# A change to a kernel

A Trainium2 kernel in Tile. Each change is traced through the code before it is run; then its result is given, and at the end why.

## The inputs

From the reference program:

~~~python
D_MODEL = 1024
BATCH = 1
SEQ = 512
DEPTH = 1
GRID_W = 64
CTX_LEN = 256
N_MOD = 6
EPS = 1e-6
NEG_INF = -1e30
D_MIX = D_MODEL
NA_HEAD_DIM = 64
D_NA = D_MIX // 2
NA_HEADS = D_NA // NA_HEAD_DIM
NA_WIN_H = 8
NA_WIN_W = 16
RPB_H = 2 * NA_WIN_H - 1
RPB_W = 2 * NA_WIN_W - 1
D_HY = D_MIX // 4
HY_ORDER = 2
HY_SHORT = 3
HY_EMB = 33
HY_FILT = 64
HY_FAST_DECAY = 0.3
HY_SLOW_DECAY = 1.5
HY_TARGET = 1e-2
D_CF = D_MIX - D_NA - D_HY
CF_KERNEL = 31
D_IN = 3 * D_NA + (HY_ORDER + 1) * D_HY + 2 * D_CF
N_EXPERTS = 16
EC_CAPACITY = 2
EXPERT_FF = 2 * D_MODEL
kernel_name = 'hybrid_na_hyena_conformer_ecmoe_dit'
~~~

The reference program's inputs, by name, type and shape:

~~~text
x: float32 [1, 512, 1024]
c: float32 [1, 1024]
ctx: float32 [1, 256, 1024]
c_ctx: float32 [1024]
w_mod: float32 [1, 1024, 6144]
b_mod: float32 [1, 6144]
norm1_g: float32 [1, 1024]
norm2_g: float32 [1, 1024]
w_in: float32 [1, 1024, 2816]
na_rpb: float32 [1, 8, 15, 31]
hy_short_w: float32 [1, 3, 768]
hy_short_b: float32 [1, 768]
hy_filt_w1: float32 [1, 33, 64]
hy_filt_b1: float32 [1, 64]
hy_filt_freq: float32 [1, 64]
hy_filt_w2: float32 [1, 64, 64]
hy_filt_b2: float32 [1, 64]
hy_filt_w3: float32 [1, 64, 1024]
hy_bias_d: float32 [1, 2, 256]
cf_dw_w: float32 [1, 31, 256]
cf_dw_b: float32 [1, 256]
cf_ln_g: float32 [1, 256]
cf_ln_b: float32 [1, 256]
w_out: float32 [1, 1024, 1024]
router_w: float32 [1, 1024, 16]
expert_w1: float32 [1, 16, 1024, 2048]
expert_w3: float32 [1, 16, 1024, 2048]
expert_w2: float32 [1, 16, 2048, 1024]
final_norm_g: float32 [1024]
~~~

## The kernel

This version passes the check below. Parts that the changes do not touch are left out, as marked.

~~~python
import math
from collections import deque
from contextlib import ExitStack
import concourse.bass as bass
import concourse.tile as tile
from concourse import mybir
from concourse._compat import with_exitstack
FT = mybir.dt.float32
FR = mybir.dt.float32r
I32 = mybir.dt.int32
U32 = mybir.dt.uint32
AF = mybir.ActivationFunctionType
OP = mybir.AluOpType
AX = mybir.AxisListType
PSUM = bass.MemoryType.PSUM
D = 1024
S = 512
NCTX = 256
E = 16
CAP = 64
FF = 2048
EPS = 1e-6
NU = 21
RPBW = 63
# ... lines 25 to 33 left out
for _name, _w in (("id", 128), ("mask", 96)):
    C1[_name] = slice(_n, _n + _w)
    _n += _w
C1N = _n
KB = [0, 8, 24, 32]
TYPE = [0, 1, 1, 2]
OFF = [15, 7, -1]
@with_exitstack
def hybrid_kernel(ctx: ExitStack, tc: tile.TileContext, a, out: bass.AP):
    nc = tc.nc
    small = ctx.enter_context(tc.tile_pool(name="small", bufs=1))
    big = ctx.enter_context(tc.tile_pool(name="big", bufs=NU))
    work = ctx.enter_context(tc.tile_pool(name="work", bufs=9))
    psum = ctx.enter_context(tc.tile_pool(name="psum", bufs=2, space=PSUM))
# ... lines 48 to 50 left out
    def U(name, dt=FT):
        used[0] += 1
        assert used[0] <= NU, name
        return big.tile([128, 2048], dt, name=name, tag="U")
    loads = deque()
    def pump(keep=0):
        while loads and loads[0] is not None and used[0] < NU - keep and len(ready) < limit[0]:
            loads.popleft()()
    def free(k=1, keep=0):
        used[0] -= k
        pump(keep)
    def free_only(k=1):
        used[0] -= k
    def psA(name="psA"):
        return psum.tile([128, 512], FT, name=name, tag="A", bufs=4)
    def psT(name="psT"):
        return psum.tile([128, 512], FT, name=name, tag="T", bufs=2)
    def psY(name="psY"):
        return psum.tile([128, 512], FT, name=name, tag="Y", bufs=2)
    def W(name="w", dt=FT):
        return work.tile([128, 514], dt, name=name, tag="w")[:, 0:512]
    mm = nc.tensor.matmul
    alt = [0]
    def copy(out_, in_):
        alt[0] ^= 1
        if alt[0]:
            nc.scalar.activation(out_, in_, AF.Copy)
        else:
            nc.vector.tensor_copy(out_, in_)
    p1 = small.tile([128, P1N], FT, name="p1")
    nc.scalar.dma_start(p1, a["p1"])
    c1 = small.tile([128, C1N], FT, name="c1")
    nc.scalar.dma_start(c1, a["c1"])
    ident = c1[:, C1["id"]]
    bmod = small.tile([32, 512], FT, name="bmod", tag="s2")
    nc.scalar.dma_start(bmod, a["bmod"])
    eps = small.tile([128, 1], FT, name="eps")
    nc.vector.memset(eps, EPS)
    ones = small.tile([128, 128], FT, name="ones")
    nc.vector.memset(ones, 1.0 / 256.0)
    g1bc = small.tile([128, D], FT, name="g1bc")
    A1 = small.tile([128, 2, 8], FT, name="A1")
    B1 = small.tile([128, 2, 8], FT, name="B1")
    A2 = small.tile([128, 8], FT, name="A2")
    B2 = small.tile([128, 8], FT, name="B2")
    rwA = small.tile([128, 8, 32], FT, name="rwA")
    nc.vector.memset(rwA, 0.0)
    rsum = small.tile([128, 16], FT, name="rsum")
# ... lines 99 to 102 left out
    rwB = small.tile([128, 16], FT, name="rwB")
    def small_t(name, n, dt=FT, bufs=4):
        return work.tile([128, n], dt, name=name, tag=name, bufs=bufs)
    def rsqrt_mean(dst, ss, n):
        v = small_t("rv", n)
        t = small_t("rt", n)
        y = small_t("ry", n, I32)
        nc.vector.tensor_scalar(v, ss, 1.0 / D, EPS, op0=OP.mult, op1=OP.add)
# ... lines 111 to 121 left out
    def load(key, src, view=lambda t: t):
        def go():
            t = U("ld")
            nc.sync.dma_start(view(t), src)
            ready[key] = t
        loads.append(go)
    def take(key):
        while key not in ready:
            assert loads and used[0] < NU, key
            go = loads.popleft()
            if go is not None:
                go()
        return ready.pop(key)
    def load_x(tag, i):
        def go():
            t = U("ld")
            nc.sync.dma_start(t.rearrange("p (b d) -> p b d", b=2), x[:, 2 * i:2 * i + 2])
            ready[tag, i] = t
        loads.append(go)
    v512 = lambda t: t.rearrange("p (k n) -> p k n", n=512)
    def load_dz():
        t = U("ld")
        nc.sync.dma_start(t[0:33, 1024:1536], a["zt"])
        nc.sync.dma_start(t[0:1, 1536:2048], a["drow"])
        nc.sync.dma_start(t[:, :1024].rearrange("p (j n) -> p j n", n=256),
                          a["decay"].rearrange("(j p) n -> p j n", p=128))
        ready["dz"] = t
    loads.append(load_dz)
    load_x("x", 0)
    def load_w3():
        t = U("ld")
        nc.sync.dma_start(t[0:64, :1024], a["fw3"])
        nc.sync.dma_start(t[64:128, :1024], a["fw3"])
        ready["fw3"] = t
    loads.append(load_w3)
    load_x("x", 1)
    def load_wm(g, k):
        c0 = 512 * ADA_C0[g]
        if g < 2:
            load(("wm", g, k), a["w_mod"][k * 128:(k + 1) * 128, c0:c0 + 2048])
        else:
            load(("wm", g, k), a["w_mod"][k * 256:(k + 1) * 256, c0:c0 + 1024].rearrange("(k p) n -> p k n", p=128),
                 lambda t: t.rearrange("p (k n) -> p k n", n=1024))
    ADA_C0 = [0, 4, 8, 10]
    def load_win(c, u):
        n, c0 = CH[c]
        w_in = a["w_in"][:, c0:c0 + n]
        kk = 2048 // n
        load(("win", c, u), w_in[u * kk * 128:(u + 1) * kk * 128].rearrange("(k p) n -> p k n", p=128),
             lambda t: t.rearrange("p (k n) -> p k n", n=n))
    CH = {"cf": (512, 2304), "hy0": (512, 1536), "hy1": (256, 2048), "q": (512, 0), "k": (512, 512), "v": (512, 1024)}
    for k in range(8):
        load_wm(0, k)
        if k == 3:
            load("dft", a["dft"].rearrange("(j p) f -> p j f", p=128), v512)
    load_win("cf", 0)
    load_win("cf", 1)
    load_wm(1, 0)
    load_win("hy1", 0)
    for k in range(1, 8):
        load_wm(1, k)
        if k == 3:
            load_win("hy0", 0)
        if k == 5:
            load("wf", a["wf"].rearrange("(j p) m f -> p j (m f)", p=128), lambda t: t.rearrange("p (j n) -> p j n", n=1024))
    load_win("hy0", 1)
    load("wi", a["wi"].rearrange("(j p) m t -> p j (m t)", p=128), v512)
    for k in range(4):
        load_wm(2, k)
    load("ctx", a["ctx"].rearrange("(j p) d -> p j d", p=128), lambda t: t.rearrange("p (k n) -> p k n", n=1024))
    for c in "qvk":
        if c != "q":
            loads.append(None)
        load_win(c, 0)
        load_win(c, 1)
    loads.append(None)
    for n in range(2):
        for u in range(2):
            load(("wo", n, u), a["w_out"][u * 512:(u + 1) * 512, n * 512:(n + 1) * 512].rearrange("(k p) n -> p k n", p=128),
                 v512)
    load_x("xr", 0)
    load_x("xr", 1)
    for e in range(E):
        for k in range(8):
            load(("w1", e, k), a["w1"][e, k * 128:(k + 1) * 128, :])
            load(("w3", e, k), a["w3"][e, k * 128:(k + 1) * 128, :])
        if e == 0:
            for k in range(4):
                load_wm(3, k)
        for j in range(8):
            load(("w2", e, j), a["w2"][e, j * 256:(j + 1) * 256].rearrange("(k p) n -> p k n", p=128),
                 lambda t: t.rearrange("p (k n) -> p k n", n=1024))
    def norm_rows(src, n, dst, ss, name):
        for i in range(n):
            nc.scalar.activation(dst[i], src[i], AF.Square, accum_out=ss[:, i:i + 1])
        rs = small.tile([128, n], FT, name=name)
        rsqrt_mean(rs, ss[:, :n], n)
        for i in range(n):
            nc.vector.tensor_scalar(dst[i], src[i], rs[:, i:i + 1], None, op0=OP.mult)
    xa = [take(("x", 0)), take(("x", 1))]
    ss = small.tile([128, 4], FT, name="ssx")
    xn = [U("xn0"), U("xn1")]
    pump(8)
    half = lambda t, i: t[:, i * D:(i + 1) * D]
    norm_rows([half(xa[b // 2], b % 2) for b in range(4)], 4, [half(xn[b // 2], b % 2) for b in range(4)], ss, "rsx")
    free_only(2)
    hr = [U("hr0"), U("hr1")]
    def transpose_rows(src, n, dst, ncol):
        for i in range(n):
            for k4 in range(2):
                p = psT("pT")
                for k in range(4):
                    nc.tensor.transpose(p[:, k * 128:(k + 1) * 128],
                                        src[i][:, (4 * k4 + k) * 128:(4 * k4 + k + 1) * 128], ident)
                copy(dst(k4, i), p.rearrange("p (k n) -> p k n", n=128) if n == 2 else
                     p.rearrange("p (k r c) -> p k r c", r=2, c=64))
    transpose_rows([half(xn[b // 2], b % 2) for b in range(4)], 4,
                   lambda k4, b: v512(hr[k4]).rearrange("p k (c r) -> p k r c", r=8)[:, :, 2 * b:2 * b + 2], 512)
    free_only(2)
    sc2 = small.tile([128, 2, 8], FT, name="sc2")
    nc.scalar.activation(sc2.rearrange("p v k -> p (v k)"), p1[:, 0:16], AF.Silu)
    SC = small.tile([128, 8, 32], FT, name="SC")
    nc.vector.tensor_copy(SC.rearrange("p k (v n) -> p v k n", v=2),
                          sc2[:, :, :, None].to_broadcast([128, 2, 8, 16]))
    dz = take("dz")
    fw3 = take("fw3")
    decay = dz[:, :1024].rearrange("p (j n) -> p j n", n=256)
    fb1, ffr, fb2 = (p1[:, P1["fb"].start + i:P1["fb"].start + i + 1] for i in range(3))
    TWO_PI = 2 * math.pi
    C_HI = 6.28125
    C_MID = float(int((TWO_PI - C_HI) * 2 ** 21)) / 2 ** 21
    C_LO = TWO_PI - C_HI - C_MID
    MAGIC = 12582912.0
    def filt_layer(dst, w, rhs, b):
        m = dst.shape[0]
        ps = psA("pF")
        mm(ps[0:m], w, rhs, start=True, stop=True)
        arg = W("arg")[0:m]
# ... lines 260 to 276 left out
    nc.scalar.activation(fw3s[:, 0:1024], fw3[:, 0:1024], AF.Copy)
    nc.gpsimd.tensor_sub(fw3s[:, 1024:2048], fw3[:, 0:1024], fw3s[:, 0:1024].bitcast(FT))
    free_only(1)
    hf = [U("hf0"), U("hf1")]
    hfv = [half(hf[j // 2], j % 2) for j in range(4)]
    def filt_out():
        for j in range(4):
            for n in range(2):
                ps = psA("pF")
                for q in range(2):
                    mm(ps, h2s[:, j * 128:(j + 1) * 128], fw3s[:, q * 1024 + n * 512:q * 1024 + (n + 1) * 512],
# ... lines 288 to 292 left out
        nc.vector.tensor_add(hfv[0][0:1, 0:512], hfv[0][0:1, 0:512], dz[0:1, 1536:2048])
        free_only(3)
        sm = U("sm")
        df = U("df")
        for j in range(4):
            nc.vector.tensor_add(v512(sm)[:, j], hfv[j][:, 0:512], hfv[j][:, 512:1024])
            nc.vector.tensor_sub(v512(df)[:, j], hfv[j][:, 512:1024], hfv[j][:, 0:512])
        free_only(2)
        return sm, df
    K = []
    def spectrum(sm, df):
        dft = v512(take("dft"))
        K.extend([U("K0"), U("K1")])
        for f in range(2):
            for ri, rhs in enumerate((sm, df)):
                pe, po = psA("pK"), psA("pK")
                for j in range(4):
                    c = ri * 256 + f * 128
                    mm(pe if j < 2 else po, dft[:, j, c:c + 128], v512(rhs)[:, j], start=(j % 2 == 0), stop=(j % 2 == 1))
                od = W("od")
                nc.scalar.activation(od, po, AF.Copy)
                nc.vector.tensor_add(v512(K[0])[:, 2 * f + ri], pe, od)
                nc.vector.tensor_sub(v512(K[1])[:, 2 * f + ri], pe, od)
        free_only(3)
    def adaln(g):
        ncol, c0 = ADA[g]
        ps = psY("pM")
        j0 = 2 if g == 3 else 0
        per = 2048 // (512 * ncol)
        for k in range(8):
            if k % per == 0:
                w = take(("wm", g, k // per)).rearrange("p (k j n) -> p k j n", k=per, n=512)
            for j in range(ncol):
                q = 32 * (j0 + j)
                mm(ps[q:q + 32], SC[:, k, :], w[:, k % per, j], start=(k == 0), stop=False)
            if k % per == per - 1:
                free_only(1)
                pump(ADA_KEEP[g])
                yield
        for j in range(ncol):
            q = 32 * (j0 + j)
            mm(ps[q:q + 32], ident[0:32, c0 + j:c0 + j + 1].to_broadcast([32, 32]), bmod, start=False, stop=True)
        row = W("mrow")
        pr = slice(32 * j0, 32 * (j0 + ncol))
        nc.scalar.activation(row[pr], ps[pr], AF.Copy)
        yield
        def bcast(dst, i, m):
            q = psY("pB")
            for j, r in enumerate(i):
                mm(q[m * j:m * j + m], ident[pr, r:r + 1].to_broadcast([32 * ncol, m]), row[pr], start=True, stop=True)
            copy(dst, q)
# ... lines 344 to 350 left out
        mT = work.tile([128, 4, 8], FT, name="mT", tag="mT", bufs=2)
# ... lines 352 to 354 left out
        def ab(dst, j, v, gain):
            d = dst.rearrange("p (j b) -> p j b", j=2)
            if gain is None:
                nc.vector.tensor_copy(d, m4[:, j:j + 2, v])
            else:
                nc.vector.scalar_tensor_tensor(d, m4[:, j:j + 2, v], 1.0, gain.rearrange("p (j b) -> p j b", j=2),
                                               op0=OP.add, op1=OP.mult)
# ... lines 362 to 378 left out
    ADA_KEEP = [6, 5, 5, 3]
    ADA = [(4, 0), (4, 4), (2, 8), (2, 10)]
    sm, df = filt_out()
    for _ in adaln(0):
        pass
    def modulate_split(src, n, v, name):
        nu = (8 * n) // 2048
        hi = [U(name + "h", FR) for _ in range(nu)]
        lo = [U(name + "l", FR) for _ in range(nu)]
        per = 2048 // n
        at = lambda t, k: t[k // per].rearrange("p (k n) -> p k n", n=n)[:, k % per]
        for k in range(8):
            nc.vector.tensor_scalar(src(k), src(k), A1[:, v, k:k + 1], B1[:, v, k:k + 1], op0=OP.mult, op1=OP.add)
            nc.scalar.activation(at(hi, k), src(k), AF.Copy)
            nc.vector.tensor_sub(at(lo, k), src(k), at(hi, k).bitcast(FT))
        return (lambda k: at(hi, k)), (lambda k: at(lo, k))
    hh, hl = modulate_split(lambda k: v512(hr[k // 4])[:, k % 4], 512, 0, "h")
    free_only(2)
    spectrum(sm, df)
    pump(6)
    def split(raw, keep):
        hi = U("wh", FR)
        lo = U("wl", FR)
        for i in range(4):
            s = slice(i * 512, (i + 1) * 512)
            nc.scalar.activation(hi[:, s], raw[:, s], AF.Copy)
            nc.gpsimd.tensor_sub(lo[:, s], raw[:, s], hi[:, s].bitcast(FT))
        free(1, keep)
        return hi, lo
    def mm3(ps, l, r, start, stop):
        mm(ps, l[0], r[0], start=start, stop=False)
        mm(ps, l[0], r[1], start=False, stop=False)
        mm(ps, l[1], r[0], start=False, stop=stop)
    mixh, mixl = {}, {}
    def mix_alloc(i):
        mixh[i] = U(f"mixh{i}", FR)
        mixl[i] = U(f"mixl{i}", FR)
    def mix_store(i, k, src):
        h = v512(mixh[i])[:, k]
        nc.scalar.activation(h, src, AF.Copy)
        nc.vector.tensor_sub(v512(mixl[i])[:, k], src, h.bitcast(FT))
    glu = U("glu")
    ycv = U("ycv")
    glt = [glu[:, i * 1024:i * 1024 + 542] for i in range(2)]
    yc = [v512(ycv)[:, i] for i in range(2)]
    tr = lambda t: t.rearrange("p (r c) -> p c r", r=8)
    cr = lambda t: t.rearrange("p (c r) -> p c r", r=8)
# ... lines 426 to 430 left out
    def evac_cf(m, ps):
        if m >= 2:
            sig[m - 2] = W("sig")
            nc.scalar.activation(sig[m - 2], ps, AF.Sigmoid)
        else:
            nc.vector.tensor_mul(tr(glt[m][:, 15:527]), cr(ps), cr(sig[m]))
    def conv_cf():
        for i in range(2):
            nc.vector.tensor_scalar(yc[i], glt[i][:, 0:512], cw[:, i, 0:1],
                                    p1[:, P1["cb"].start + i:P1["cb"].start + i + 1], op0=OP.mult, op1=OP.add)
            for j in range(1, 31):
                nc.vector.scalar_tensor_tensor(yc[i], glt[i][:, j:j + 512], cw[:, i, j:j + 1], yc[i],
                                               op0=OP.mult, op1=OP.add)
                if j % 2 == 0:
                    yield
    def ln_cf():
        ps = psY("pL")
# ... lines 448 to 450 left out
        for i in range(2):
            nc.vector.tensor_sub(yc[i], yc[i], ps)
            sq.append(W("sq"))
            nc.scalar.activation(sq[i], yc[i], AF.Square)
        yield
        ps = psY("pL")
        for i in range(2):
# ... lines 458 to 460 left out
        nc.scalar.activation(sd, ps, AF.Sqrt, bias=eps)
        nc.vector.reciprocal(rs, sd)
        for i in range(2):
# ... lines 464 to 467 left out
            mix_store(1, 2 + i, yc[i])
        free_only(2)
        yield
    sw = p1[:, P1["sw"]].rearrange("p (i k) -> p i k", i=6)
    hx = [None, None, None]
    def evac_hy(i, ps):
# ... lines 474 to 477 left out
        u = work.tile([128, 514], FT, name="u", tag="w")
        nc.vector.memset(u[:, 0:1], 0.0)
        nc.vector.memset(u[:, 513:514], 0.0)
        nc.scalar.activation(tr(u[:, 1:513]), cr(ps), AF.Copy)
        d = v512(hx[0])[:, i] if i < 4 else v512(hx[1])[:, i - 4]
        nc.vector.tensor_scalar(d, u[:, 1:513], sw[:, i, 1:2], p1[:, P1["sb"].start + i:P1["sb"].start + i + 1],
                                op0=OP.mult, op1=OP.add)
        nc.vector.scalar_tensor_tensor(d, u[:, 0:512], sw[:, i, 0:1], d, op0=OP.mult, op1=OP.add)
        nc.vector.scalar_tensor_tensor(d, u[:, 2:514], sw[:, i, 2:3], d, op0=OP.mult, op1=OP.add)
    def hyena():
        wf = take("wf").rearrange("p (j m f) -> p j m f", j=2, m=2)
        wi = take("wi").rearrange("p (j m t) -> p j m t", j=4, m=2)
        hz = v512(hx[1])
        zT = hx[1][:, 1024:2048].rearrange("p (m j c) -> p m j c", m=2, j=2)
        for o in range(2):
# ... lines 493 to 495 left out
            for i in range(2):
# ... lines 497 to 500 left out
                fold.append(f)
            yield
            for m in range(2):
                p = psT("pT")
# ... lines 505 to 508 left out
                copy(zT[:, m], p.rearrange("p (j c) -> p j c", j=2))
            yield
            Y = U("Y")
            Yv = Y.rearrange("p (f m c) -> p f m c", f=4, m=2)
            Kv = [k_.rearrange("p (f r o c) -> p f r o c", f=2, r=2, o=2)[:, :, :, o] for k_ in K]
            for f in range(4):
# ... lines 515 to 521 left out
                nc.vector.tensor_mul(tb, ps, Kv[f // 2][:, f % 2, 1:2].to_broadcast([128, 2, 256]))
                nc.gpsimd.tensor_sub(Yv[:, f, 0], ta[:, 0], tb[:, 1])
                nc.gpsimd.tensor_add(Yv[:, f, 1], ta[:, 1], tb[:, 0])
                yield
            yield
            for i in range(2):
                ps = psY("pH").rearrange("p (m t) -> p m t", m=2)
# ... lines 529 to 535 left out
                nc.vector.tensor_sub(cv[:, 511:255:-1], ps[:, 0], ym[:, 0:256])
                gate = v512(hx[0])[:, 2 * o + i]
                if o == 0:
                    nc.vector.tensor_mul(hz[:, i], cv, gate)
                else:
                    nc.vector.tensor_mul(cv, cv, gate)
                    mix_store(1, i, cv)
                yield
            free_only(1)
        free_only(6)
        pump(PKEEP[0])
    Q, KK, kv = [], [], {}
    HALF = [slice(0, 64), slice(64, 128)]
    def evac_q(m, ps):
        if m % 2 == 0:
            Q.append(U("Q", FR))
        for s in range(2):
            r, o = HALF[s], HALF[1 - s]
            c = slice((2 * (m % 2) + s) * 512, (2 * (m % 2) + s + 1) * 512)
            nc.scalar.activation(Q[-1][r, c], ps[r], AF.Copy, scale=-0.125)
            nc.vector.scalar_tensor_tensor(Q[-1][o, c], ps[r], -0.125, Q[-1][r, c].bitcast(FT), op0=OP.mult, op1=OP.subtract)
    def dup_k(hi, lo, ps):
        for s in range(2):
            r, o = HALF[s], HALF[1 - s]
            nc.scalar.activation(hi[s][r], ps[r], AF.Copy)
            nc.scalar.activation(hi[s][o], ps[r], AF.Copy)
            nc.vector.tensor_sub(lo[r], ps[r], hi[s][r].bitcast(FT))
    def evac_k(m, ps):
        t = KK[m]
        dup_k([t[:, 0:512], t[:, 512:1024]], t[:, 1024:1536], ps)
    def evac_v(b, ps):
        if b == 0:
            kv["v"] = U("v")
        copy(v512(kv["v"])[:, b], ps)
    PKEEP = [11]
    def project(c, ntile, evac, order=None, ctx_part=None, keep=0):
        n, _ = CH[c]
        pss = {}
        nu = 2 if n == 512 else 1
        kk = 8 // nu
        parts = []
        for u in range(nu):
            raw = take(("win", c, u))
            hi, lo = split(raw, keep)
            vw = lambda t: t.rearrange("p (k n) -> p k n", n=n)
            hi, lo = vw(hi), vw(lo)
            parts.append((hi, lo))
            for m in (order or range(ntile)):
                if u == 0:
                    pss[m] = psA("pP")
                for k in range(kk):
                    kg = u * kk + k
                    s = slice(m * 128, (m + 1) * 128)
                    st, sp = kg == 0, kg == 7
                    if c == "v":
                        mm3(pss[m], (hh(kg)[:, s], hl(kg)[:, s]), (hi[:, k], lo[:, k]), st, sp)
                    else:
                        mm3(pss[m], (hi[:, k, s], lo[:, k, s]), (hh(kg), hl(kg)), st, sp)
                if u == nu - 1:
                    evac(m, pss.pop(m))
                yield
            if ctx_part is None:
                free(2, keep)
        if ctx_part is not None:
            yield from ctx_part(parts)
            free(2 * nu, keep)
    def drive(main, *bg):
        bg = [b for b in bg if b is not None]
        for _ in main:
            for b in list(bg):
                if next(b, "end") == "end":
                    bg.remove(b)
        return bg
    def finish(*gens):
        for g in gens:
            for _ in g:
                pass
    ada1 = adaln(1)
    rest = drive(project("cf", 4, evac_cf, order=[2, 3, 0, 1], keep=5), ada1)
    conv = conv_cf()
    finish(ada1)
    ada2 = adaln(2)
    drive(project("hy1", 2, lambda m, ps: evac_hy(m + 4, ps), keep=5), ada2)
    hyg = hyena()
    drive(project("hy0", 4, evac_hy, keep=5), ada2, hyg)
    finish(ada2)
    def ctx_prep():
        cx = take("ctx")
        rows = [half(cx, i) for i in range(2)]
        cn = U("cn")
        cnr = [half(cn, i) for i in range(2)]
        ssc = small.tile([128, 2], FT, name="ssc")
        norm_rows(rows, 2, cnr, ssc, "rsc")
        free_only(1)
        yield
        hcr = U("hcr")
        v256 = hcr.rearrange("p (k n) -> p k n", n=256)
        transpose_rows(cnr, 2, lambda k4, i: v256[:, 4 * k4:4 * k4 + 4, 128 * i:128 * i + 128], 256)
        free_only(1)
        yield
        kv["hc"] = modulate_split(lambda k: v256[:, k], 256, 1, "hc")
        free_only(1)
        yield
    ctxp = ctx_prep()
    drive(project("q", 4, evac_q, keep=6), ctxp, hyg, hyg)
    finish(ctxp, hyg)
    def ctx_k(parts):
        ch, cl = kv["hc"]
        KK.extend([U("KK", FR) for _ in range(4)])
        kv["kcl"] = U("kcl", FR)[:, 0:1024].rearrange("p (m n) -> p m n", n=256)
        for m2 in range(2):
            ps = psA("pC").rearrange("p (m n) -> p m n", n=256)
            for mi in range(2):
                m = 2 * m2 + mi
                s = slice(m * 128, (m + 1) * 128)
                for kg in range(8):
                    hi, lo = parts[kg // 4]
                    mm3(ps[:, mi], (hi[:, kg % 4, s], lo[:, kg % 4, s]), (ch(kg), cl(kg)), kg == 0, kg == 7)
                t = KK[m]
                dup_k([t[:, 1536:1792], t[:, 1792:2048]], kv["kcl"][:, m], ps[:, mi])
    def ctx_v(parts):
        ch, cl = kv["hc"]
        for j in range(2):
            ps = psA("pC")
            s = slice(j * 128, (j + 1) * 128)
            for kg in range(8):
                hi, lo = parts[kg // 4]
                mm3(ps, (ch(kg)[:, s], cl(kg)[:, s]), (hi[:, kg % 4], lo[:, kg % 4]), kg == 0, kg == 7)
                if kg == 3:
                    yield
            copy(vc[:, j], ps)
            yield
    vc = U("vc")[:, 0:1024].rearrange("p (m n) -> p m n", n=512)
    drive(project("v", 4, evac_v, ctx_part=ctx_v, keep=6), conv, conv, conv)
    finish(conv)
    finish(ln_cf())
    vblk = lambda c: vv[:, c // 16] if c % 16 == 0 else vo[:, c // 16]
    mask = c1[:, C1["mask"]].rearrange("p (t n) -> p t n", t=3)
    rp = a["rpb"]
    TM = {}
    def build_tm(hp):
        TM[hp] = U("tm").rearrange("p (n w) -> p n w", w=256)
        nc.gpsimd.memset(TM[hp][:, 6], 0.0)
        for s in range(2):
            g = W("g")[:, 0:8 * RPBW]
            src = bass.AP(tensor=rp.tensor, offset=rp.offset + (2 * hp + s) * 15 * RPBW,
                          ap=[[1, 16], [RPBW, 8], [1, 7 * RPBW + 48]])
            nc.gpsimd.dma_start(g[:, 0:7 * RPBW + 48], src)
            gv = g.rearrange("p (r w) -> p w r", w=RPBW)
            for t in range(3):
                nc.gpsimd.tensor_sub(TM[hp][:, 2 * t + s].rearrange("p (j r) -> p j r", r=8),
                                     mask[:, t, :, None].to_broadcast([128, 32, 8]),
                                     gv[:, 46 - OFF[t]:(14 - OFF[t] if OFF[t] < 15 else None):-1, ::-1])
    parts = []
    for u in range(2):
        parts.append([t.rearrange("p (k n) -> p k n", n=512) for t in split(take(("win", "k", u)), 5)])
    ctx_k(parts)
    free_only(2)
    build_tm(0)
    for m in range(4):
        ps = psA("pP")
        s = slice(m * 128, (m + 1) * 128)
        for k in range(8):
            hi, lo = parts[k // 4]
            mm3(ps, (hi[:, k % 4, s], lo[:, k % 4, s]), (hh(k), hl(k)), k == 0, k == 7)
        evac_k(m, ps)
    loads.popleft()
    free(8, 5)
    vodd = U("vodd")
    vv = v512(kv["v"])
    vo = v512(vodd)
    for i in range(3):
        nc.gpsimd.dma_start(vo[0:64, i], vv[64:128, i])
        nc.gpsimd.dma_start(vo[64:128, i], vv[0:64, i + 1])
    mix_alloc(0)
    xr = []
    wov = {}
    def load_wo(n, u):
        hi, lo = split(take(("wo", n, u)), 6)
        wov[n, u] = (v512(hi), v512(lo))
    xblk = lambda b: xr[b // 2][:, (b % 2) * D:(b % 2 + 1) * D]
    tok = small.tile([128, 4], FT, name="tok")
    nc.gpsimd.iota(tok, pattern=[[128, 4]], base=0, channel_multiplier=1, allow_small_or_imprecise_dtypes=True)
    aff2 = small.tile([16, 256], FT, name="aff2")
    ssq = small.tile([128, 4, 2], FT, name="ssq")
    affT = small.tile([16, 512], FT, name="affT")
    rsT = small.tile([128, 4], FT, name="rsT")
    def scores(hp, b, s):
        r = HALF[s]
        qt, kk = Q[hp // 2], KK[hp]
        q0 = (2 * (hp % 2) + s) * 512 + 128 * b
        q = qt[:, q0:q0 + 128]
        k0 = 8 * KB[b]
        ps = psA("pS")
        mm(ps[:, 0:256], q, kk[:, s * 512 + k0:s * 512 + k0 + 256], start=True, stop=False)
        mm(ps[:, 0:256], q[r], kk[r, 1024 + k0:1024 + k0 + 256], start=False, stop=True)
        mm(ps[:, 256:512], q, kk[:, 1536 + 256 * s:1792 + 256 * s], start=True, stop=False)
        mm(ps[:, 256:512], q[r], kv["kcl"][r, hp], start=False, stop=True)
        p = W("P")
        i = 2 * TYPE[b] + s
        m2 = small_t("m2", 4, bufs=6)
        nc.vector.tensor_tensor_reduce(out=p.rearrange("p (a n) -> p a n", a=2), in0=ps.rearrange("p (a n) -> p a n", a=2),
                                       in1=TM[hp][:, i:7:6 - i], scale=1.0, scalar=3e38,
                                       op0=OP.add, op1=OP.min, accum_out=m2[:, 0:1])
        nc.scalar.activation(p, p, AF.Exp, scale=-1.0, bias=m2[:, 0:1], accum_out=m2[:, 1:2])
        nc.vector.reciprocal(m2[:, 2:3], m2[:, 1:2])
        nc.vector.tensor_scalar(p, p, m2[:, 2:3], None, op0=OP.mult)
        return p
    def ptrans(p):
        t = psT("pT")
        for i in range(4):
            nc.tensor.transpose(t[:, i * 128:(i + 1) * 128], p[:, i * 128:(i + 1) * 128], ident)
        pt = W("PT")
        copy(pt, t)
        return pt
    def av(b, hp, pts):
        ps = psY("pO")
        for i in range(4):
            for s in range(2):
                h = 2 * hp + s
                v = vblk(KB[b] + 16 * i) if i < 2 else vc[:, i - 2]
                mm(ps[64 * s:64 * s + 64, 0:128], v[:, 64 * h:64 * h + 64], pts[s][:, i * 128:(i + 1) * 128],
                   start=(i == 0), stop=(i == 3))
        h = tr(v512(mixh[0])[:, hp])[:, 16 * b:16 * b + 16]
        nc.scalar.activation(h, cr(ps[:, 0:128]), AF.Copy)
        nc.vector.tensor_sub(tr(v512(mixl[0])[:, hp])[:, 16 * b:16 * b + 16], cr(ps[:, 0:128]), h.bitcast(FT))
    def attention():
        ps = deque()
        pend = deque()
        steps = [(hp, b, s) for hp in range(4) for b in range(4) for s in range(2)]
        wos = deque([(0, 0), (0, 1), (1, 0), (1, 1)])
        for i in range(len(steps) + 2):
            if i < len(steps):
                hp, b, s = steps[i]
                if b == 0 and s == 0 and hp < 3:
                    build_tm(hp + 1)
                ps.append(scores(*steps[i]))
            if i >= 2:
                hp, b, s = steps[i - 2]
                pend.append(ptrans(ps.popleft()))
                if s == 1:
                    av(b, hp, [pend.popleft(), pend.popleft()])
                    if b == 3:
                        free(2 + hp % 2, 2)
                        load_wo(*wos.popleft())
                        if hp == 1:
                            xr.extend([take(("xr", 0)), take(("xr", 1))])
    def out_proj(n, b):
        ps = psA("pX")
        for i, k in enumerate((4, 5, 6, 7, 0, 1, 2, 3)):
            mm3(ps, [v512(m[k // 4])[:, k % 4, 128 * b:128 * b + 128] for m in (mixh, mixl)],
                [w[:, k % 4] for w in wov[n, k // 4]], i == 0, i == 7)
            yield
        s = slice(n * 512, (n + 1) * 512)
        t = W("t")
        nc.vector.tensor_mul(t, ps, g1bc[:, s])
        nc.vector.tensor_add(xblk(b)[:, s], xblk(b)[:, s], t)
        nc.scalar.activation(t, xblk(b)[:, s], AF.Square, accum_out=ssq[:, b, n:n + 1])
    xTr = {}
    def x_rows(b, k4):
        p = psT("pT")
        for k in range(4):
            nc.tensor.transpose(p[:, k * 128:(k + 1) * 128], xblk(b)[:, (4 * k4 + k) * 128:(4 * k4 + k + 1) * 128], ident)
        xTr[b, k4] = W("xT")
        copy(xTr[b, k4], p)
    def route(b):
        s1 = small_t("s1", 1)
        nc.vector.tensor_add(s1, ssq[:, b, 0:1], ssq[:, b, 1:2])
        rs = rsT[:, b:b + 1]
        rsqrt_mean(rs, s1, 1)
        x_rows(b, 1)
        yield
        pl = psY("pR")
        for k4 in range(2):
            for k in range(4):
                mm(pl[32 * k:32 * k + 32, 0:128], rwA[:, 4 * k4 + k], xTr[b, k4][:, k * 128:(k + 1) * 128],
                   start=(k4 == 0), stop=(k4 == 1))
        lt = W("lt")[:, 0:128]
        nc.scalar.activation(lt, pl[:, 0:128], AF.Copy)
        yield
        p2 = psY("pR")
        mm(p2[:, 0:16], lt, rsum, start=True, stop=True)
        lg = small_t("lg", 16)
        nc.vector.scalar_tensor_tensor(lg, p2[:, 0:16], rs, rwB, op0=OP.mult, op1=OP.add)
        mx = small_t("mx", 1)
        nc.vector.tensor_reduce(out=mx, in_=lg, axis=AX.X, op=OP.min)
        ex = small_t("ex", 16)
        sm_ = small_t("sme", 2)
        nc.scalar.activation(ex, lg, AF.Exp, scale=-1.0, bias=mx, accum_out=sm_[:, 0:1])
        nc.vector.reciprocal(sm_[:, 1:2], sm_[:, 0:1])
        nc.vector.tensor_scalar(ex, ex, sm_[:, 1:2], None, op0=OP.mult)
        yield
        p3 = psY("pR")
        nc.tensor.transpose(p3[0:16, 0:128], ex, ident)
        nc.vector.tensor_copy(affT[:, 128 * b:128 * b + 128], p3[0:16, 0:128])
    def modulate2(dst, src, k):
        alt[0] ^= 1
        if alt[0]:
            nc.scalar.activation(dst, src, AF.Identity, scale=A2[:, k:k + 1], bias=B2[:, k:k + 1])
        else:
            nc.vector.tensor_scalar(dst, src, A2[:, k:k + 1], B2[:, k:k + 1], op0=OP.mult, op1=OP.add)
    vals = small.tile([16, 2, CAP], FT, name="vals")
    idxf = small.tile([16, 2, CAP], FT, name="idxf")
    lv = [small.tile([16, CAP], FT, name=f"lv{i}") for i in range(2)]
    li = [small.tile([16, CAP], U32, name=f"li{i}") for i in range(2)]
    lf = [small.tile([16, CAP], FT, name=f"lf{i}") for i in range(2)]
    def best(i, t0, t1):
        src, nxt = affT[:, t0:t1], aff2[0:16, 0:t1 - t0]
        todo = None
        for r in range(CAP // 8):
            s = slice(8 * r, 8 * r + 8)
            nc.vector.max(lv[i][:, s], src)
            if todo is not None:
                nc.vector.max_index(*todo)
            todo = (li[i][:, s], lv[i][:, s], src)
            if r < CAP // 8 - 1:
                nc.vector.match_replace(out=nxt, in_to_replace=lv[i][:, s], in_values=src, imm_value=-1.0)
            src, nxt = nxt, src
        nc.vector.max_index(*todo)
        nc.vector.tensor_scalar(lf[i], li[i], float(t0), None, op0=OP.add)
    attention()
    free(4, 2)
    limit[0] = 99
    pump(2)
    def steps(g, at):
        for i, _ in enumerate(g):
            for other in at.get(i, ()):
                next(other, None)
    def one(f, *args):
        f(*args)
        yield
    PE = {mybir.EngineType.PE}
    first = [out_proj(n, b) for b in range(2) for n in range(2)]
    for g in first:
        for _ in range(7):
            next(g)
    rt = [route(b) for b in range(4)]
    left = lambda b: one(x_rows, b, 0)
    with tc.manual_schedule(engines={mybir.EngineType.PE}):
        finish(*first)
        steps(out_proj(0, 2), {1: [left(0)], 2: [rt[0]], 3: [left(1)], 4: [rt[1]], 5: [rt[0]], 6: [rt[1]], 7: [rt[0]]})
        steps(out_proj(0, 3), {0: [rt[1]], 3: [rt[0]], 4: [rt[1]], 5: [left(2)]})
        free(4, 0)
        steps(out_proj(1, 2), {3: [left(3)]})
        steps(out_proj(1, 3), {3: [rt[2]], 5: [rt[2]], 7: [rt[2]]})
        next(rt[3])
        finish(rt[2], rt[3])
    free(8, 1)
    best(0, 0, 256)
    best(1, 256, 512)
    sel = small.tile([16, CAP], FT, name="sel")
    bc = lambda t: t[:, None, :].to_broadcast([16, 2, CAP])
    rv = lambda t: t[:, ::-1]
    nc.vector.tensor_tensor(sel, lv[0], rv(lv[1]), op=OP.is_ge)
    nc.vector.tensor_sub(lf[0], lf[0], rv(lf[1]))
    nc.vector.tensor_mul(sel, sel, lf[0])
    nc.vector.tensor_tensor(idxf, bc(sel), rv(lf[1])[:, None, :].to_broadcast([16, 2, CAP]), op=OP.add)
    nc.vector.tensor_tensor(vals, bc(lv[0]), rv(lv[1])[:, None, :].to_broadcast([16, 2, CAP]), op=OP.max)
    pi = psY("pI")
    nc.tensor.transpose(pi[:, 0:16], idxf.rearrange("e a b -> e (a b)"), ident[0:16, 0:16])
    nc.tensor.transpose(pi[:, 16:32], vals.rearrange("e a b -> e (a b)"), ident[0:16, 0:16])
    ig = small.tile([128, 32], FT, name="ig")
    nc.vector.tensor_copy(ig, pi[:, 0:32])
    def gather(i):
        pb = psY("pB")
        for s in range(2):
            mm(pb[:, 64 * s:64 * s + 64], ident[0:16, 2 * i + s:2 * i + s + 1].to_broadcast([16, 128]), idxf[:, 0],
               start=True, stop=True)
        g = W("ohg")
        for b in range(4):
            nc.vector.tensor_scalar(g[:, 128 * b:128 * b + 128], pb[:, 0:128], tok[:, b:b + 1], rsT[:, b:b + 1],
                                    op0=OP.is_equal, op1=OP.mult)
        yield
        for k4 in range(2):
            p = psT("pT")
            for k in range(4):
                for b in range(4):
                    mm(p[:, k * 128:(k + 1) * 128], xblk(b)[:, (4 * k4 + k) * 128:(4 * k4 + k + 1) * 128],
                       g[:, b * 128:(b + 1) * 128], start=(b == 0), stop=(b == 3))
                modulate2(xT[:, 4 * k4 + k], p[:, k * 128:(k + 1) * 128], 4 * k4 + k)
                yield
    def scatter(e, yg, oh):
        for c in range(4):
            for h in range(2):
                pr = slice(64 * h, 64 * h + 64)
                ps = psT("pZ")
                mm(ps, oh[pr, 128 * c:128 * c + 128], yg[pr], start=True, stop=True)
                s = slice(512 * h, 512 * h + 512)
                nc.vector.tensor_add(ablk(c)[:, s], (ablk if e else xblk)(c)[:, s], ps)
    iota, g2h = g1bc[:, 0:512], g1bc[:, 512:1024]
    nc.gpsimd.iota(iota, pattern=[[1, 512]], base=0, channel_multiplier=0, allow_small_or_imprecise_dtypes=True)
    xhU = U("xh")
    xT = half(xhU, 0).rearrange("p (k n) -> p k n", k=8)
    hT = half(xhU, 1).rearrange("p (f n) -> p f n", f=16)
    first = gather(0)
    next(first)
    nc.gpsimd.dma_start(p1[0:8, 0:128], a["fng"].rearrange("(r p) -> r p", p=128))
    prev = None
    acc = []
    ablk = lambda b: half(acc[b // 2], b % 2)
    def base(c, h):
        mm(z[c][h], ident, ablk(c)[:, 512 * h:512 * h + 512], start=True, stop=False)
    for e in range(E):
        if e == E - 1:
            ctx.enter_context(tc.manual_schedule(engines={mybir.EngineType.PE}))
        cs = slice(64 * (e % 2), 64 * (e % 2) + 64)
        last = e == E - 1
        oh = W("oh", FR if last else FT)
        nc.vector.tensor_scalar(oh, iota, ig[:, e:e + 1], None, op0=OP.is_equal)
        pa = [psA("pa") for _ in range(4)]
        for k in range(8):
            if e == 0:
                next(first)
            w1, w3 = take(("w1", e, k)), take(("w3", e, k))
            for f in range(4):
                s = slice(512 * f, 512 * f + 512)
                mm(pa[f][0:64], xT[:, k, cs], w1[:, s], start=(k == 0), stop=(k == 7))
                mm(pa[f][64:128], xT[:, k, cs], w3[:, s], start=(k == 0), stop=(k == 7))
            free(2, 2 if e == 1 and k < 2 else 0)
            if k == 1 and prev is not None:
                if e == 1:
                    acc = [U("acc0"), U("acc1")]
                scatter(*prev)
            if last and k == 6:
                for h in range(2):
                    p = psT("pB")
# ... lines 962 to 964 left out
                    copy(fg[:, 512 * h:512 * h + 512], p)
            if last and k == 4:
                fg = half(U("fg"), 0)
        au = [W("au") for _ in range(4)]
        for f in range(4):
            copy(au[f], pa[f])
        if e % 2 == 1 and e + 1 < E:
            finish(gather(e // 2 + 1))
            if e + 3 == E:
                free_only(2)
        if last:
            z = [[psA("z"), psA("z")] for c in range(2)]
        for f in range(4):
            if last:
# ... lines 979 to 983 left out
            sl = work.tile([128, 4, 64], FT, name="sl", tag="sl", bufs=2)
# ... lines 985 to 988 left out
        py = psY("py")
        for j in range(8):
            w2 = take(("w2", e, j))
            for i in range(2):
                f = 2 * j + i
                for h in range(2):
                    mm(py[64 * h:64 * h + 64], hT[:, f], w2[:, i * 1024 + 512 * h:i * 1024 + 512 * h + 512],
                       start=(f == 0), stop=(f == 15))
            free(1, 0)
            if last and j in (2, 5):
                base(2, j // 3)
        if e == 0:
# ... lines 1001 to 1008 left out
    for h in range(2):
        r, o, cs = HALF[h], HALF[1 - h], slice(512 * h, 512 * h + 512)
        copy(ys[r, cs], yg[r])
        nc.vector.tensor_sub(ys[o, cs], yg[r], ys[r, cs].bitcast(FT))
# ... lines 1013 to 1015 left out
    for c in range(4):
# ... lines 1017 to 1022 left out
        nc.vector.tensor_add(s1, s2[:, 0:1], s2[:, 1:2])
        sd, v, r0, t, rs = (small_t(i, 1) for i in ("rv", "rt", "mx", "rv", "r1"))
        nc.scalar.activation(sd, s1, AF.Sqrt, scale=1.0 / D, bias=eps)
        nc.vector.tensor_scalar(v, s1, -0.5 / D, -0.5 * EPS, op0=OP.mult, op1=OP.add)
# ... lines 1027 to 1029 left out
        for h in range(2):
            s = slice(512 * h, 512 * h + 512)
            nc.vector.scalar_tensor_tensor(o[:, s], z[c][h], rs, fg[:, s], op0=OP.mult, op1=OP.mult)
            nc.sync.dma_start(out[128 * c:128 * c + 128, s], o[:, s])
# ... lines 1034 to 1094 left out
_OUTS = [((512, 1024), 'float32')]
def kernel(**inputs):
# ... lines 1097 to 1105 left out
    for name, v in host.items():
        v = _np.ascontiguousarray(v)
        arrays[f"in_{name}_dram"] = v
        args[name] = nc.dram_tensor(f"in_{name}_dram", v.shape, _mybir.dt.from_np(v.dtype), kind="ExternalInput").ap()
    shape, dtype = _OUTS[0]
    o = nc.dram_tensor("out_0_dram", shape, _mybir.dt.from_np(_np.dtype(dtype)), kind="ExternalOutput").ap()
# ... lines 1112 to 1116 left out
~~~

## The check

Each version is built for the chip and then run in the instruction-level simulator with its race detector on. The run must end, and the outputs must be finite and agree with the reference within bounds. A version can fail by a data race, a semaphore race, a deadlock, NaN or inf, wrong values, a read of memory that it has not written, or a refusal by the build. The simulator fills memory that was never written with NaN and refuses most reads of bytes that still belong to an earlier tile. Tile gives a tile its slot at its first write; tiles of one tag take their slots in the order in which the code first writes them, while other ready work may be reordered; a deadlock over slots is found when the kernel is built.

## Change 1, to the kernel above

~~~diff
--- before.py
+++ after.py
@@ -195,12 +195,13 @@
         load_win(c, 0)
         load_win(c, 1)
     loads.append(None)
-    for n in range(2):
-        for u in range(2):
+    for u in (1, 0):
+        for n in range(2):
             load(("wo", n, u), a["w_out"][u * 512:(u + 1) * 512, n * 512:(n + 1) * 512].rearrange("(k p) n -> p k n", p=128),
                  v512)
-    load_x("xr", 0)
-    load_x("xr", 1)
+            if u and not n:
+                load_x("xr", 0)
+                load_x("xr", 1)
     for e in range(E):
         for k in range(8):
             load(("w1", e, k), a["w1"][e, k * 128:(k + 1) * 128, :])
@@ -568,6 +569,7 @@
             kv["v"] = U("v")
         copy(v512(kv["v"])[:, b], ps)
     PKEEP = [11]
+    PK = [2, 4, 2, 1]
     def project(c, ntile, evac, order=None, ctx_part=None, keep=0):
         n, _ = CH[c]
         pss = {}
@@ -692,15 +694,25 @@
     ctx_k(parts)
     free_only(2)
     build_tm(0)
-    for m in range(4):
-        ps = psA("pP")
-        s = slice(m * 128, (m + 1) * 128)
-        for k in range(8):
-            hi, lo = parts[k // 4]
-            mm3(ps, (hi[:, k % 4, s], lo[:, k % 4, s]), (hh(k), hl(k)), k == 0, k == 7)
-        evac_k(m, ps)
     loads.popleft()
-    free(8, 5)
+    pump()
+    wov = {}
+    def load_wo(n, u, keep):
+        hi, lo = split(take(("wo", n, u)), keep)
+        wov[n, u] = (v512(hi), v512(lo))
+    pss = [psA("pP") for _ in range(4)]
+    for u in range(2):
+        for m in range(4):
+            s = slice(m * 128, (m + 1) * 128)
+            for k in range(4):
+                hi, lo = parts[u]
+                mm3(pss[m], (hi[:, k, s], lo[:, k, s]), (hh(4 * u + k), hl(4 * u + k)), u + k == 0, u + k == 4)
+            if u:
+                evac_k(m, pss[m])
+        if u == 0:
+            free_only(2)
+            load_wo(0, 1, 2)
+    free(6, 4)
     vodd = U("vodd")
     vv = v512(kv["v"])
     vo = v512(vodd)
@@ -708,11 +720,17 @@
         nc.gpsimd.dma_start(vo[0:64, i], vv[64:128, i])
         nc.gpsimd.dma_start(vo[64:128, i], vv[0:64, i + 1])
     mix_alloc(0)
-    xr = []
-    wov = {}
-    def load_wo(n, u):
-        hi, lo = split(take(("wo", n, u)), 6)
-        wov[n, u] = (v512(hi), v512(lo))
+    def out_part(n):
+        for b in range(4):
+            ps = psA("pX")
+            for k in range(4):
+                mm3(ps, [v512(m[1])[:, k, 128 * b:128 * b + 128] for m in (mixh, mixl)],
+                    [w[:, k] for w in wov[n, 1]], k == 0, k == 3)
+                yield
+            s = slice(n * 512, (n + 1) * 512)
+            t = W("t")
+            nc.vector.tensor_mul(t, ps, g1bc[:, s])
+            nc.gpsimd.tensor_add(xblk(b)[:, s], xblk(b)[:, s], t)
     xblk = lambda b: xr[b // 2][:, (b % 2) * D:(b % 2 + 1) * D]
     tok = small.tile([128, 4], FT, name="tok")
     nc.gpsimd.iota(tok, pattern=[[128, 4]], base=0, channel_multiplier=1, allow_small_or_imprecise_dtypes=True)
@@ -763,28 +781,37 @@
         ps = deque()
         pend = deque()
         steps = [(hp, b, s) for hp in range(4) for b in range(4) for s in range(2)]
-        wos = deque([(0, 0), (0, 1), (1, 0), (1, 1)])
+        parts = [out_part(0), out_part(1)]
+        build_tm(1)
         for i in range(len(steps) + 2):
             if i < len(steps):
-                hp, b, s = steps[i]
-                if b == 0 and s == 0 and hp < 3:
-                    build_tm(hp + 1)
                 ps.append(scores(*steps[i]))
+            if i < 16:
+                next(parts[0])
+            elif i < 32:
+                next(parts[1])
             if i >= 2:
                 hp, b, s = steps[i - 2]
                 pend.append(ptrans(ps.popleft()))
                 if s == 1:
                     av(b, hp, [pend.popleft(), pend.popleft()])
                     if b == 3:
-                        free(2 + hp % 2, 2)
-                        load_wo(*wos.popleft())
-                        if hp == 1:
-                            xr.extend([take(("xr", 0)), take(("xr", 1))])
+                        free(2 + hp % 2, PK[hp])
+                        if hp < 2:
+                            build_tm(hp + 2)
+                        if hp in (1, 2):
+                            load_wo(hp - 1, 0, 2)
+            if i == 15:
+                finish(parts[0])
+                free_only(2)
+                load_wo(1, 1, 2)
+        finish(parts[1])
+        free(4, 2)
     def out_proj(n, b):
         ps = psA("pX")
-        for i, k in enumerate((4, 5, 6, 7, 0, 1, 2, 3)):
-            mm3(ps, [v512(m[k // 4])[:, k % 4, 128 * b:128 * b + 128] for m in (mixh, mixl)],
-                [w[:, k % 4] for w in wov[n, k // 4]], i == 0, i == 7)
+        for k in range(4):
+            mm3(ps, [v512(m[0])[:, k, 128 * b:128 * b + 128] for m in (mixh, mixl)],
+                [w[:, k] for w in wov[n, 0]], k == 0, k == 3)
             yield
         s = slice(n * 512, (n + 1) * 512)
         t = W("t")
@@ -853,10 +880,11 @@
             src, nxt = nxt, src
         nc.vector.max_index(*todo)
         nc.vector.tensor_scalar(lf[i], li[i], float(t0), None, op0=OP.add)
+    xr = [take(("xr", 0)), take(("xr", 1))]
     attention()
-    free(4, 2)
+    free(4, 1)
     limit[0] = 99
-    pump(2)
+    pump(1)
     def steps(g, at):
         for i, _ in enumerate(g):
             for other in at.get(i, ()):
@@ -867,17 +895,16 @@
     PE = {mybir.EngineType.PE}
     first = [out_proj(n, b) for b in range(2) for n in range(2)]
     for g in first:
-        for _ in range(7):
+        for _ in range(3):
             next(g)
     rt = [route(b) for b in range(4)]
     left = lambda b: one(x_rows, b, 0)
     with tc.manual_schedule(engines={mybir.EngineType.PE}):
         finish(*first)
-        steps(out_proj(0, 2), {1: [left(0)], 2: [rt[0]], 3: [left(1)], 4: [rt[1]], 5: [rt[0]], 6: [rt[1]], 7: [rt[0]]})
-        steps(out_proj(0, 3), {0: [rt[1]], 3: [rt[0]], 4: [rt[1]], 5: [left(2)]})
-        free(4, 0)
-        steps(out_proj(1, 2), {3: [left(3)]})
-        steps(out_proj(1, 3), {3: [rt[2]], 5: [rt[2]], 7: [rt[2]]})
+        steps(out_proj(0, 2), {1: [left(0)], 2: [rt[0]], 3: [left(1)]})
+        steps(out_proj(1, 2), {0: [rt[1]], 1: [rt[0]], 2: [rt[1]], 3: [rt[0]]})
+        steps(out_proj(0, 3), {0: [rt[1]], 1: [rt[0]], 2: [rt[1], left(2)]})
+        steps(out_proj(1, 3), {0: [left(3)], 1: [rt[2]], 2: [rt[2]]})
         next(rt[3])
         finish(rt[2], rt[3])
     free(8, 1)
~~~

### Trace

1. Hunks in order.
   - Load queue: becomes wo(0,1), xr0, xr1, wo(1,1), wo(0,0), wo(1,0), then the expert weights.
   - `PK = [2, 4, 2, 1]`: new keep values.
   - k projection: split into two passes over four open "A" tiles, with `load_wo(0, 1, 2)` between them; `free(8, 5)` becomes `free_only(2)` plus `free(6, 4)`.
   - `out_part(n)`: new; adds the mix1 half of the output projection into `xblk` during attention.
   - `attention()`: `build_tm` moves, `load_wo` moves, and `free_only(2)` and `free(4, 2)` are added.
   - `out_proj`: only the mix0 half remains.
   - `xr` is taken before attention; keeps go from 2 to 1.
   - Manual PE order is re-laid and `free(4, 0)` removed; `free(8, 1)` is kept.

2. Base slot count of tag "U" (21 slots) before the k weights. Live: hh and hl 4, hc 2, Q 2, v 1, vc 1, mix1 2, which is 12. The k parts add 4 and `ctx_k` adds KK 4 and kcl 1, giving 21. `assert used[0] <= NU` holds in the passing code, so `used` is at most 21 there while at least 21 tiles are live. The counter therefore equals the live tiles exactly, without slack. This does not depend on the left-out lines.

3. The k pass. After `free_only(2)` (hc) the count is 19, and `build_tm(0)` makes it 20. `loads[0]` is the None after k1, so `loads.popleft()` drops the right entry. `pump()` loads wo(0,1): 21. The start flag `u + k == 0` holds only at u=0,k=0, and `u + k == 4` only at u=1,k=3 (u=0 reaches 3). Each of the four accumulators is its own `[128, 512]` fp32 bank, so no second group clears it midway; the Trainium skill says `first_mm` clears only its own bank. The two earlier pC tiles are evacuated by `dup_k`. Correct sums.

4. `load_wo(0, 1, 2)` at u=0: `free_only(2)` gives 19, hi and lo 21, raw freed 20. The slots for hi and lo come from parts[0], whose last readers are the u=0 matmuls just before; nothing cyclic. `free(6, 4)` (hh, hl, parts[1]) gives 14, and the pump to 17 loads xr0, xr1, wo(1,1), if the unseen initial `limit` permits; otherwise `take` loads them. vodd 18, mix0 20.

5. Is `xr` used before it exists? `xblk` closes over it, and `xr = [take(("xr", 0)), take(("xr", 1))]` runs before `attention()`, which is the first call to iterate `out_part`. The gpsimd add reads `xblk` and `t`, both SBUF, so no PSUM operand reaches that engine. Closed by the assignment's position.

6. Attention by hand.
   - `build_tm(1)`: 21.
   - i=0..15: sixteen `next(parts[0])` match 4 blocks by 4 yields, and i=15's `finish` runs the last tail.
   - i=9 (hp 0): free 2 gives 19; tm2 gives 20.
   - i=15: `free_only(2)` (wov[0,1]) gives 18; wo(1,1) hi and lo 20, raw freed 19.
   - i=17 (hp 1): free 3 gives 16; wo(0,0) is loaded, 17; tm3 18; split 20, then 19.
   - i=25 (hp 2): free 2 gives 17; the pump reaches at most 19; wo(1,0) split 21, then 20.
   - i=33 (hp 3): free 3 (KK3, TM3, Q1) gives 17.
   - After the loop, `finish(parts[1])` and `free(4, 2)`, which covers wov[1,1] 2 and mix1 2.
   No assertion trips, and every decrement so far names tiles that are really dead.

7. Following `free(4, 1)` (v, vc, kcl, vodd), what remains besides weights is wov[0,0] 2, wov[1,0] 2, mix0 2, xr 2, so 8. With `limit[0] = 99`, `pump(1)` fills to 20: 12 expert weights are queued. Counter 20, live 20.

8. Routing order. `route` has three yields and an end; rt[0] advances at out_proj(0,2) i=2, (1,2) i=1 and 3, (0,3) i=1, which completes it. rt[1] completes at (0,3) i=2. left(2) follows both block-2 tails. left(3) runs in (1,3) i=0 and reads only columns 0:512 of block 3, finished by (0,3). rt[2] starts after block 2 and rt[3] after (1,3). Data order is sound.

9. `free(8, 1)` is unchanged. Which eight does it cover now? Before the change they were wov[1,*] 4 and mix 4, with wov[0,*] released by the removed `free(4, 0)`. Now wov[0,1], wov[1,1] and mix1 were already deducted in `attention()` (2 + 4). What dies here is wov[0,0] 2, wov[1,0] 2, mix0 2: six, not eight. Cross-check: wov and mix total 12 units; deductions now are 2 + 4 + 8 = 14, against 4 + 8 = 12 before. The counter falls two below the live tiles.

10. Does the shortfall only let loads wait longer, or does it block? After `free(8, 1)` the counter is 12, while 14 tiles live (xr 2 and 12 weights). `pump(1)` loads while `used < 20`, hence 8 more: 20 weights plus xr 2, 22 tiles for 21 slots. The twenty are w1/w3 of expert 0 (16) and wm(3,0..3). Then `xhU = U("xh")` is accepted by the assertion at counter 21 but is the 23rd live tile.

11. Who could give a slot to the 20th load? xr is read by every `gather` until gather(7) at e=13. The w1/w3 tiles are released by expert 0's matmuls, which read `xT[:, k, cs]`; xT lies in `xhU`. `xhU`'s first write (`modulate2`) follows the 20th load in tag "U", so it cannot take a slot before that load.

12. Could wm tiles be released early instead, since their matmuls read only SC and the weight? The call to `adaln(3)` is not printed; the printed lines call only groups 0 to 2, and the omitted block under `if e == 0:` after `py` is a likely place. Its accumulator is `psY("pM")`. If it stands there, `pM` is first written after `py` of expert 0 in tag "Y", and `py` reads hT, again in `xhU`. That closes this exit. Even with one slot gained for the 20th load, xh would need another, two in all.

13. Weighing. PSUM groups, generator counts, operand placement and read-before-write all held. The over-count at `free(8, 1)` follows from printed lines: load 20 waits for a slot, a slot waits for expert 0's matmuls, these wait for xT, and xT waits behind load 20. Only the unseen place of `adaln(3)` leaves a small doubt. The forecast is a slot deadlock, found while the kernel is built, before any value could be compared.

Verdict before the run: it deadlocks (chance of passing: 6 in 100).

### Result

The version deadlocked.

~~~text
DeadlockException: Deadlock detected!
Tile ld_3229 (needed by I-3230, InstDMACopy from kernel.py::125) is waiting for a slot of tag 'U' of pool 'big' (bufs=21); all of that tag's slots are held by ld_1861, ld_1863, ld_2639, ld_2839, ld_2841, ld_2843, ld_2848, ld_2850, ld_2852, ld_2854, ld_2856, ld_2858, ld_2860, ld_2862, ld_3215, ld_3217, ld_3219, ld_3221, ld_3223, ld_3225, ld_3227.
If the tiles on a line above must be live at the same time, raise bufs= for their tag or give some of them another tag.
  line 1139, in kernel: with _tile.TileContext(nc, schedule_with_timeline_sim=True) as tc:
~~~

## Trying a fix

Steps 9 to 11 found this fault. ld_1861 and ld_1863 fit xr; the other 19 holders are weights. ld_3229 is load 20, tile 22 for 21 slots. `free(8, 1)` must count six: wov[0,0], wov[1,0] and mix0, two each.

~~~diff
--- before.py
+++ after.py
@@ -908,5 +908,5 @@
         next(rt[3])
         finish(rt[2], rt[3])
-    free(8, 1)
+    free(6, 1)
     best(0, 0, 256)
     best(1, 256, 512)
~~~

With six deducted, the counter is 14, equal to xr plus 12 weights. `pump(1)` adds six loads and reaches 20, and `xhU` takes slot 21. The expert loop then starts from the same occupancy as in the passing kernel: xr, 18 weights and xh. The other changed frees match dead tiles. What remains is a second fault hidden so far, in the new order of the PE work, the 9 work tiles or the split sums; the traced order makes that unlikely. Chance of passing: 90 in 100.

The patched version passed the check.

The run confirms that deducting six instead of eight removes the slot deadlock and that the check's value bounds and race detector accept the new order; the patched version was not run on a chip. The patch cures the miscount for the check and gives up nothing of the change: only two loads, for which no slot is left beside `xh`, are put off. The printed lines show no other call to mend. That ld_1861 and ld_1863 are `xr` is likely, inferred from their early numbers.

## Why change 1 failed

`used` only counts; a tile's slot returns when its last access, read or write, is done. The deciding rule is the check's: Tile gives a slot at a tile's first write, and tiles of one tag are first written in code order, so `xh` cannot pass a load ahead of it. Before the change, `free(4, 0)` and `free(8, 1)` together matched the twelve `wov` and mix tiles, which kept the loads within the slots.

On a chip. The build stops while the instructions are being ordered, so no program exists and nothing reaches a chip.

The trace in hindsight. The forecast was right, by the right cause. Step 9 decided it, and steps 10 and 11 gave the consequence; the run of the patched version bears them out.

One false claim, in step 2: "This does not depend on the left-out lines". The allocation of mix1 and parts of `hyena` and `ln_cf` are not printed, and the assertion bounds only the counter, from above, so "equals the live tiles exactly" does not follow from it either. With mix1 taken as live, its total of 21 recounts correctly, and the count traced on from it fits the two early tiles and 19 weights of the holder list.

Step 12 guessed where `adaln(3)` is called. The result settles that no early release of its weights saved load 20; the place itself stays unprinted. The trace named no second fault, and the patched version showed none.

To carry over. When a change moves, adds or removes manual slot deductions such as `free` and `free_only`, list the tiles that each call covers afterwards and check that each tile is deducted only once. A counter below the live tiles lets prefetch loads take the slot that a later tile needs.
